# A change to a kernel

A Trainium2 kernel in Tile for eight cores. Each change is traced through the code before it is run; then its result is given, and at the end why.

## The inputs

From the reference program:

~~~python
D_MODEL = 1024
BATCH = 1
SEQ = 2048
DEPTH = 1
CHUNK = 64
MIX_WIDTH = D_MODEL
ATTN_WIDTH = MIX_WIDTH // 2
SGU_WIDTH = MIX_WIDTH - ATTN_WIDTH
HEAD_DIM = 64
N_HEADS = ATTN_WIDTH // HEAD_DIM
KV_HEADS = 2
GQA_GROUP = N_HEADS // KV_HEADS
WINDOW = 128
WINDOW_CHUNKS = WINDOW // CHUNK
ROPE_THETA = 10000.0
SGU_BLOCK = 128
SGU_GROUPS = 4
SGU_GROUP_DIM = SGU_WIDTH // SGU_GROUPS
Q_DIM = N_HEADS * HEAD_DIM
KV_DIM = KV_HEADS * HEAD_DIM
IN_DIM = Q_DIM + 2 * KV_DIM + 2 * SGU_WIDTH
D_FF = int(math.ceil((8 * D_MODEL / 3) / 256) * 256)
NORM_EPS = 1e-6
NEG_INF = -1e30
kernel_name = "hymba_swa_sink_gmlp_sandwich_block"
_drawn_inputs = setup_float32
def setup_float32(seed: int = 0) -> dict:
    key = jax.random.key(0)
    ks = jax.random.split(key, 18)
    f32 = jnp.float32
    def gain(k, n):
        return 1.0 + 0.05 * jax.random.normal(k, (DEPTH, n), f32)
    return {
        "x": jax.random.normal(ks[0], (BATCH, SEQ, D_MODEL), f32),
        "norm_mix_pre": gain(ks[1], D_MODEL),
        "norm_mix_post": gain(ks[2], D_MODEL),
        "w_in": jax.random.normal(ks[3], (DEPTH, D_MODEL, IN_DIM), f32) * D_MODEL ** -0.5,
        "attn_sinks": 0.5 * jax.random.normal(ks[4], (DEPTH, N_HEADS), f32),
        "sgu_ln_g": gain(ks[5], SGU_WIDTH),
        "sgu_ln_b": 0.02 * jax.random.normal(ks[6], (DEPTH, SGU_WIDTH), f32),
        "sgu_w": jax.random.normal(ks[7], (DEPTH, SGU_GROUPS, SGU_BLOCK, SGU_BLOCK), f32) * SGU_BLOCK ** -0.5,
        "sgu_b": 1.0 + 0.1 * jax.random.normal(ks[8], (DEPTH, SGU_GROUPS, SGU_BLOCK), f32),
        "norm_out_attn": gain(ks[9], ATTN_WIDTH),
        "norm_out_sgu": gain(ks[10], SGU_WIDTH),
        "w_out": jax.random.normal(ks[11], (DEPTH, MIX_WIDTH, D_MODEL), f32) * MIX_WIDTH ** -0.5,
        "norm_ffn_pre": gain(ks[12], D_MODEL),
        "norm_ffn_post": gain(ks[13], D_MODEL),
        "w_gate": jax.random.normal(ks[14], (DEPTH, D_MODEL, D_FF), f32) * D_MODEL ** -0.5,
        "w_up": jax.random.normal(ks[15], (DEPTH, D_MODEL, D_FF), f32) * D_MODEL ** -0.5,
        "w_down": jax.random.normal(ks[16], (DEPTH, D_FF, D_MODEL), f32) * D_FF ** -0.5,
    }
def setup_float32(seed=0):
    import zlib
    import numpy as np
    out = dict(_drawn_inputs(seed))
    spreads = {}
    factors = {'attn_sinks': 8.0, 'sgu_ln_g': 3.015, 'sgu_ln_b': 7.019}
    for name, (base, spread) in spreads.items():
        noise = np.random.default_rng([zlib.crc32(name.encode()), seed]).standard_normal(out[name].shape)
        drawn = base * np.exp(spread * noise) if base else spread * noise
        out[name] = __import__('jax').numpy.asarray(drawn.astype(out[name].dtype))
    for name, factor in factors.items():
        out[name] = (out[name] * factor).astype(out[name].dtype)
    return out
def setup_inputs():
    return {k: jnp.asarray(v).astype(jnp.bfloat16) for k, v in setup_float32(0).items()}
~~~

## The kernel

This version passes the check below. Parts that the changes do not touch are left out, as marked.

~~~python
import contextlib
import ml_dtypes
import numpy as np
import concourse.bass as bass
import concourse.tile as tile
from concourse import mybir
from concourse.libnrt import (
    PhysicalAddress,
    get_dma_mask_from_physical,
    logical_to_physical_core_id,
)
BF = mybir.dt.bfloat16
F32 = mybir.dt.float32
AF = mybir.ActivationFunctionType
ALU = mybir.AluOpType
AX = mybir.AxisListType
D = 1024
FF = 2816
NFF = FF // 128
EPS = 1e-6
POOL = mybir.EngineType.Pool
SP = mybir.EngineType.SP
def input_shard_spec():
    return {}
def _tables():
    pos = np.maximum(np.arange(-64, 2048), 0).astype(np.float32)
    inv = (1.0 / (np.float32(10000.0) ** (np.arange(0, 64, 2, dtype=np.float32) / np.float32(64)))).astype(np.float32)
    ang = pos[:, None] * inv[None, :]
    c, s = np.cos(ang), np.sin(ang)
    mask = np.zeros((2112, 1), np.float32)
    mask[64:192] = -1e30
    return np.concatenate([c, -s, s, mask], axis=1).astype(ml_dtypes.bfloat16)
def kernel(tc, ins, outs):
    nc = tc.nc
    out = outs[0]
    x = ins["x"][0]
    def kview(name):
        return ins[name][0].rearrange("(k p) n -> p k n", p=128)
    w_in, w_out, w_gate, w_up, w_down = map(kview, ("w_in", "w_out", "w_gate", "w_up", "w_down"))
    tbl = nc.inline_tensor(_tables(), name="ropetbl")
    idt = nc.inline_tensor(np.eye(128).astype(ml_dtypes.bfloat16), name="identtbl")
    indt = nc.inline_tensor(np.kron(np.eye(4), np.ones((1, 128))).astype(ml_dtypes.bfloat16), name="indtbl")
    pid = nc.sync.partition_id()
    with contextlib.ExitStack() as es_:
        cp = es_.enter_context(tc.sbuf_pool(name="const", bufs=1))
        wp = es_.enter_context(tc.sbuf_pool(name="wring", bufs=10))
        ap_ = es_.enter_context(tc.sbuf_pool(name="acts", bufs=2))
        sm = es_.enter_context(tc.sbuf_pool(name="small", bufs=2))
        mmp = es_.enter_context(tc.psum_pool(name="mm", bufs=6))
        tpp = es_.enter_context(tc.psum_pool(name="tp", bufs=2))
        def mm():
            return mmp.tile([128, 512], F32, name="mm", tag="mm")
        at = mm
        def tp():
            return tpp.tile([128, 8, 128], BF, name="tp", tag="tp")
        ident = cp.tile([128, 128], BF, name="ident")
        nc.scalar.dma_start(ident[:], idt[:, :])
        gpre = cp.tile([8, 128], BF, name="gpre")
        nc.gpsimd.dma_start(gpre[:], ins["norm_mix_pre"][0].rearrange("(r c) -> r c", c=128))
        prow = cp.tile([24, 128], BF, name="prow")
        for (nm, lo, n) in (("norm_ffn_pre", 0, 8), ("norm_out_attn", 8, 4), ("norm_out_sgu", 12, 4),
                            ("norm_ffn_post", 16, 8)):
            nc.gpsimd.dma_start(prow[lo:lo + n, :], ins[nm][0].rearrange("(r c) -> r c", c=128))
        sinkb = cp.tile([128, 8], BF, name="sinkb")
        nc.gpsimd.dma_start(sinkb[:], ins["attn_sinks"][0:1, :].to_broadcast([128, 8]))
        wq2 = [wp.tile([128, 4096], BF, name="w", tag="w") for _ in range(2)]
        wq4 = [w[:, 0:3072].rearrange("p (k n) -> p k n", n=768) for w in wq2]
        wqkv = [wq4[k // 4][:, k % 4, :] for k in range(8)]
        def qload(eng, k0, k1):
            eng.dma_start(wq4[k0 // 4][:, k0 % 4:k0 % 4 + k1 - k0, :], w_in[:, k0:k1, 0:768])
        qload(nc.scalar, 0, 1)
        xt = [ap_.tile([128, D], BF, name=f"x{t}", tag=f"x{t}", bufs=1) for t in range(2)]
        for c0 in (0, 512):
            nc.sync.dma_start(xt[0][:, c0:c0 + 512], x[bass.ds(pid * 256, 128), c0:c0 + 512])
        qload(nc.sync, 1, 2)
        qload(nc.sync, 2, 4)
        qload(nc.sync, 4, 6)
        xh = ap_.tile([64, D], BF, name="xh", tag="xh", bufs=1)
        nc.sync.dma_start(xh[:], x[bass.ds((pid * 256 + 1984) % 2048, 64), :])
        qload(nc.sync, 6, 8)
        cs2 = cp.tile([128, 2, 97], BF, name="cs2")
        nc.sync.dma_start(cs2[:], tbl[bass.ds(pid * 256 + 64, 256), :].rearrange("(t p) c -> p t c", p=128))
        nc.sync.dma_start(xt[1][:], x[bass.ds(pid * 256 + 128, 128), :])
        csh = cp.tile([64, 97], BF, name="csh")
        nc.sync.dma_start(csh[:], tbl[bass.ds(pid * 256, 64), :])
        cs = [cs2[:, 0, :], cs2[:, 1, :], csh[:]]
        def wload(src, k0, k1, c0, c1):
            w = wp.tile([128, 4096], BF, name="w", tag="w")
            n = c1 - c0
            v = w[:, 0:(k1 - k0) * n].rearrange("p (k n) -> p k n", n=n)
            nc.sync.dma_start(v, src[:, k0:k1, c0:c1])
            return v
        def bload(name, n):
            t_ = cp.tile([128, n], BF, name=name + "_b")
            nc.sync.dma_start(t_[:], ins[name][0:1, :].to_broadcast([128, n]))
            return t_
        wv = wload(w_in, 0, 8, 1280, 1792)
        sw = cp.tile([128, 4, 128], BF, name="sw")
# ... lines 99 to 101 left out
        bl = cp.tile([36, 128], BF, name="bl")
        br = cp.tile([36, 512], BF, name="br")
        ind = cp.tile([4, 512], BF, name="ind")
        lnb4 = cp.tile([4, 512], BF, name="lnb4")
# ... lines 106 to 114 left out
        mhalf = cp.tile([128, 1], F32, name="mhalf")
        nc.vector.memset(mhalf[:], -0.5)
        epst = cp.tile([128, 1], F32, name="epst")
        nc.vector.memset(epst[:], EPS)
        dummy = cp.tile([128, 1], F32, name="dummy")
        nc.scalar.activation(dummy[:], mhalf[:], AF.Exp)
        wz = cp.tile([128, 512], BF, name="wz")
        nc.vector.memset(wz[:], 0.0)
        def keep_warm(n):
            pz = mm()
            for i in range(n):
                nc.tensor.matmul(pz[:], wz[:, 0:128], wz[:], start=True, stop=True)
        keep_warm(6)
        ones64 = cp.tile([128, 64], BF, name="ones64")
        nc.gpsimd.memset(ones64[:], 1.0)
        def rstd_from(a, b=None, np_=128):
            r = sm.tile([128, 1], F32, name="rstd", tag="rstd", bufs=12)
            ms = sm.tile([128, 1], F32, name="ms", tag="ms", bufs=8)
            nc.gpsimd.tensor_scalar(ms[0:np_], a, EPS, 1.0, ALU.add, ALU.mult)
            if b is not None:
                nc.gpsimd.tensor_scalar(ms[0:np_], b, ms[0:np_], 1.0, ALU.add, ALU.mult)
            nc.gpsimd.tensor_tensor(r[0:np_], ms[0:np_], mhalf[0:np_], ALU.pow)
            return r
        def meansq(in_, n, np_=128, total=None):
            junk = sm.tile([128, D], BF, name="junk", tag="junk", bufs=1)
            s = sm.tile([128, 1], F32, name="ssq", tag="ssq", bufs=8)
            nc.scalar.activation(junk[0:np_, 0:n], in_, AF.Square, scale=float((total or n) ** -0.5), accum_out=s[0:np_])
            return s
        es_.enter_context(tc.manual_schedule(engines={mybir.EngineType.PE, mybir.EngineType.Activation, POOL, mybir.EngineType.DVE}))
        xT = cp.tile([128, 8, 320], BF, name="xT")
        rs = [None, None, None]
        def xnorm(src, n, idx):
            rs[idx] = rstd_from(meansq(src[:], D, n)[0:n], None, n)
        def xT_scalar(p, off, ks):
            for k in ks:
                nc.scalar.activation(xT[:, k, off:off + 128], p[:, k, :], AF.Copy, scale=gx[:, k:k + 1])
        def xT_vector(p, off, n, a, b):
            nc.vector.tensor_tensor(xT[:, a:b, off:off + n], p[:, a:b, 0:n],
                                    gx[:, a:b].unsqueeze(2).to_broadcast([128, b - a, n]), ALU.mult)
        def xtrans(p, src, n, ks):
            for k in ks:
                nc.tensor.transpose(p[:, k, 0:n], src[0:n, k * 128:(k + 1) * 128], ident[0:n, 0:n])
        pkv2 = mm()
        pq, pkv = [None, None], [pkv2[:, 0:256], pkv2[:, 256:512]]
        def qkv(t, ks):
            if pq[t] is None:
                pq[t] = mm()
            for k in ks:
                lhs = xT[:, k, 64 + 128 * t:192 + 128 * t]
                nc.tensor.matmul(pkv[t], lhs, wqkv[k][:, 512:768], start=k == 0, stop=k == 7)
                nc.tensor.matmul(pq[t][:], lhs, wqkv[k][:, 0:512], start=k == 0, stop=k == 7)
        kT = cp.tile([128, 320], BF, name="kT")
        hk = ap_.tile([64, 128], BF, name="hk", bufs=1)
        Vw = [cp.tile([128, 2, 65], BF, name=f"Vw{i}", tag=f"Vw{i}") for i in range(4)]
        qT = [None, None]
        mixT = [ap_.tile([128, 8, 128], BF, name="mixT") for _ in range(2)]
        hT = cp.tile([128, 8, 256], BF, name="hT")
        hff = cp.tile([128, NFF, 256], BF, name="hff")
        x2 = [None, None]
        def rope(src, c, n, nh, m1, m2):
            cosb = c[0:n, 0:32].unsqueeze(1).to_broadcast([n, 2 * nh, 32])
            nsin = c[0:n, 32:64].unsqueeze(1).to_broadcast([n, nh, 32])
            psin = c[0:n, 64:96].unsqueeze(1).to_broadcast([n, nh, 32])
            s4 = src.rearrange("p (h a d) -> p h a d", a=2, d=32)
            m4 = m2.rearrange("p (h a d) -> p h a d", a=2, d=32)
            nc.vector.tensor_tensor(m4[:, :, 0, :], s4[:, :, 1, :], nsin, ALU.mult)
            nc.vector.tensor_tensor(m4[:, :, 1, :], s4[:, :, 0, :], psin, ALU.mult)
            nc.vector.tensor_tensor(m1.rearrange("p (h d) -> p h d", d=32), src.rearrange("p (h d) -> p h d", d=32), cosb, ALU.mult)
        def halo_mm():
            p = mm()
            for k in range(8):
                nc.tensor.matmul(p[0:64, 0:256], xT[:, k, 0:64], wqkv[k][:, 512:768], start=k == 0, stop=k == 7)
                if k == 1:
                    yield "m0"
            yield "mm"
            hn = ap_.tile([64, 256], BF, name="hn", bufs=1)
            nc.scalar.activation(hn[:], p[0:64, 0:256], AF.Copy, scale=rs[2][0:64])
            nc.gpsimd.tensor_copy(Vw[0][0:64, :, 0:64], hn[:, 128:256].rearrange("p (g d) -> p g d", d=64))
            yield "hn"
            hm1 = ap_.tile([64, 128], BF, name="hm1", tag="hm1", bufs=3)
            hm2 = ap_.tile([64, 128], BF, name="hm2", tag="hm2", bufs=3)
            rope(hn[:, 0:128], cs[2], 64, 2, hm1[:], hm2[:])
            nc.vector.tensor_tensor(hk[:], hm1[:], hm2[:], ALU.add)
            yield "hk"
        def attn_chain(t):
            qn = ap_.tile([128, 640], BF, name="qn")
            kv = pkv[t][:, 128:256].rearrange("p (g d) -> p g d", d=64)
            if t == 0:
                nc.scalar.activation(qn[:, 512:640], pkv[t][:, 0:128], AF.Copy, scale=rs[t][:])
                nc.scalar.activation(Vw[1][:, :, 0:64], kv, AF.Copy, scale=rs[t][:])
            nc.vector.tensor_scalar(qn[:, 0:512], pq[t][:], rs[t][:], None, ALU.mult)
            if t == 1:
                nc.vector.tensor_scalar(qn[:, 512:640], pkv[t][:, 0:128], rs[t][:], None, ALU.mult)
                nc.vector.tensor_scalar(Vw[3][:, :, 0:64], kv, rs[t][:], None, ALU.mult)
            yield "evac"
            m1 = ap_.tile([128, 640], BF, name="m1")
            m2 = ap_.tile([128, 640], BF, name="m2")
            rope(qn[:], cs[t], 128, 10, m1[:], m2[:])
            yield "rope1"
            qr = ap_.tile([128, 5, 2, 64], BF, name="qr")
            nc.vector.tensor_tensor(qr[:, 4].rearrange("p g d -> p (g d)"), m1[:, 512:640], m2[:, 512:640], ALU.add)
            nc.vector.tensor_tensor(qr[:, 0:4].rearrange("p j g d -> p g j d"),
                                    m1[:, 0:512].rearrange("p (g j d) -> p g j d", g=2, d=64),
                                    m2[:, 0:512].rearrange("p (g j d) -> p g j d", g=2, d=64), ALU.add)
            nc.gpsimd.tensor_copy(Vw[2 * t][64:128, :, 0:64], Vw[2 * t + 1][0:64, :, 0:64])
            if t == 0:
                nc.gpsimd.tensor_copy(Vw[2][0:64, :, 0:64], Vw[1][64:128, :, 0:64])
            yield "rope"
            p = tp()
            for j in (4, 0, 1, 2, 3):
                nc.tensor.transpose(p[:, j, :], qr[:, j].rearrange("p g d -> p (g d)"), ident[:])
            yield "tq"
            nc.vector.tensor_copy(kT[:, 64 + 128 * t:192 + 128 * t], p[:, 4, :])
            q_ = ap_.tile([128, 4, 128], BF, name="qT")
            nc.vector.tensor_copy(q_[:], p[:, 0:4, :])
            yield "qT"
            if t == 0:
                ph = tp()
                nc.tensor.transpose(ph[:, 0, 0:64], hk[:], ident[0:64, 0:64])
                nc.vector.tensor_copy(kT[:, 0:64], ph[:, 0, 0:64])
                yield "hT"
            es = sm.tile([128, 8], F32, name="es")
            pss, nbs = [], []
            for g in range(2):
                ps = at()[:].rearrange("p (j k) -> p j k", j=4)
                for j in range(4):
                    for c in range(2):
                        masked = t == 0 and c == 0
                        if masked:
                            nc.tensor.matmul(ps[0:64, j, :], ones64[64 * g:64 * g + 64], mkb[64 * g:64 * g + 64], start=True, stop=False)
                        nc.tensor.matmul(ps[64 * c:64 * c + 64, j, :],
                                         q_[64 * g:64 * g + 64, j, 64 * c:64 * c + 64],
                                         kT[64 * g:64 * g + 64, 128 * t + 64 * c:128 * t + 64 * c + 128],
                                         start=not masked, stop=True)
                pss.append(ps)
                yield f"score{g}"
            for g in range(2):
                mx = sm.tile([128, 4], F32, name="mx", bufs=4)
                nc.vector.tensor_reduce(mx[:], pss[g], AX.X, ALU.max)
                nb = sm.tile([128, 4], F32, name="nb", bufs=4)
# ... lines 255 to 260 left out
            for g in range(2):
                pb = ap_.tile([128, 4, 128], BF, name="pb")
# ... lines 263 to 268 left out
            for g in range(2):
# ... lines 270 to 272 left out
                pt_ = ap_.tile([128, 4, 128], BF, name="pT")
# ... lines 274 to 276 left out
            a = ap_.tile([128, 512], BF, name="a", tag="a", bufs=4)
            pas = []
            for g in range(2):
                pa = at()[:, 0:260].rearrange("p (j d) -> p j d", d=65)
                for j in range(4):
                    for c in range(2):
                        nc.tensor.matmul(pa[64 * c:64 * c + 64, j, :], pT[g][:, j, 64 * c:64 * c + 64],
                                         Vw[2 * t + c][:, g, :], start=True, stop=True)
                pas.append(pa)
                yield f"pv{g}"
            dens = [sm.tile([128, 4], F32, name="den", bufs=4) for _ in range(2)]
# ... lines 288 to 305 left out
        def sgu_chain(t):
            def proj(p, w, ks):
                for k in ks:
                    nc.tensor.matmul(p[:], xT[:, k, 64 + 128 * t:192 + 128 * t], w[:, k, :], start=k == 0, stop=k == 7)
            pv = mm()
            for i in range(4):
                proj(pv, wv, range(2 * i, 2 * i + 2))
                yield f"v{i}"
            gv = ap_.tile([128, 512], BF, name="gv", tag="gv")
            nc.scalar.activation(gv[:], pv[:], AF.Gelu, scale=rs[t][:])
            yield "gv"
            def gstats():
                st = sm.tile([128, 6], F32, name="bst")
                nc.vector.bn_stats(st[:], gv[:])
                mv = sm.tile([128, 2], F32, name="mv")
                nc.vector.bn_aggr(mv[:], st[:])
                return mv, rstd_from(mv[:, 1:2])
            if t == 0:
                mv, r = gstats()
                yield "gst"
            pu = mm()
            proj(pu, wu, range(4))
            yield "u0"
            proj(pu, wu, range(4, 8))
            yield "u1"
            if t == 1:
                mv, r = gstats()
                yield "gst"
            gu = ap_.tile([128, 512], BF, name="gu", tag="a", bufs=4)
            nc.scalar.activation(gu[:], pu[:], AF.Gelu, scale=rs[t][:])
            yield "gu"
            nc.vector.tensor_scalar(gv[:], gv[:], mv[:, 0:1], r[:], ALU.subtract, ALU.mult)
            nc.vector.tensor_tensor(gv[:], gv[:], lng[:], ALU.mult)
            yield "ln"
            pg = at()
            nc.tensor.matmul(pg[:], bl[:], br[:], start=True, stop=False)
            for g in range(4):
                nc.tensor.matmul(pg[:, 128 * g:128 * g + 128], swT[:, g, :], gv[:, 128 * g:128 * g + 128], start=False, stop=g == 3)
            yield "gate"
            s = ap_.tile([128, 512], BF, name="s")
            nc.vector.tensor_tensor(s[:], pg[:], gu[:], ALU.mult)
            yield "smul"
            r = rstd_from(meansq(s[:], 512)[:])
            yield "snorm"
            nc.vector.tensor_scalar(s[:], s[:], r[:], None, ALU.mult)
            yield "ssc"
            p = tp()
            for k in range(4):
                nc.tensor.transpose(p[:, k, :], s[:, 128 * k:128 * k + 128], ident[:])
            nc.vector.tensor_tensor(mixT[t][:, 4:8, :], p[:, 0:4, :], gfull[:, 12:16, :], ALU.mult)
            yield "sT"
        def post_stats(pm, n, gain):
            s = meansq(pm[:], 512, total=D)
            y = ap_.tile([128, 512], BF, name="y", bufs=3)
            nc.vector.tensor_tensor(y[:], pm[:], gain[:, 512 * n:512 * n + 512], ALU.mult)
            return s, y
        def post_apply(y, r, res, dst, n):
            sl = slice(512 * n, 512 * n + 512)
            nc.vector.scalar_tensor_tensor(dst[:, sl], y[:], r[:], res[:, sl], ALU.mult, ALU.add)
        def out_chain(t):
            pm = [mm(), mm()]
            def half(n, k0, k1):
                for k in range(k0, k1):
                    nc.tensor.matmul(pm[n][:], mixT[t][:, k, :], wo[k // 4][:, k % 4, 512 * n:512 * n + 512],
                                     start=k == 0, stop=k == 7)
            ss, ys = [], []
            for (n, q) in (((0, 0), (1, 0), (0, 1), (1, 1))):
                half(n, 4 * q, 4 * q + 4)
                if q == 1:
                    ss.append(meansq(pm[n][:], 512, total=D))
                if n == 1 and q == 1:
                    r = rstd_from(ss[0][:], ss[1][:])
                yield f"o{n}{q}"
                if q == 1:
                    y = ap_.tile([128, 512], BF, name="y", bufs=3)
                    nc.vector.tensor_tensor(y[:], pm[n][:], gpm[:, 512 * n:512 * n + 512], ALU.mult)
                    ys.append(y)
                    yield f"y{n}"
            xx = ap_.tile([128, D], F32, name="x2")
            x2[t] = xx
            sq = []
            for n in range(2):
                post_apply(ys[n], r, xt[t], xx, n)
                sq.append(meansq(xx[:, 512 * n:512 * n + 512], 512, total=D))
                if n == 1:
                    r = rstd_from(sq[0][:], sq[1][:])
                yield f"x2{n}"
            h = ap_.tile([128, D], BF, name="h", tag="h")
            nc.scalar.activation(h[:, 704:1024], xx[:, 704:1024], AF.Copy, scale=r[:])
            for (a_, b_) in ((0, 512), (512, 704)):
                nc.vector.tensor_scalar(h[:, a_:b_], xx[:, a_:b_], r[:], None, ALU.mult)
            yield "hs"
            for n in range(2):
                p = tp()
                for k in range(4 * n, 4 * n + 4):
                    nc.tensor.transpose(p[:, k, :], h[:, 128 * k:128 * k + 128], ident[:])
                nc.vector.tensor_tensor(hT[:, 4 * n:4 * n + 4, 128 * t:128 * t + 128], p[:, 4 * n:4 * n + 4, :],
                                        gfull[:, 4 * n:4 * n + 4, :], ALU.mult)
                yield f"h{n}"
        pgt = tp()
        nc.tensor.transpose(pgt[:, 0, 0:8], gpre[:], ident[0:8, 0:8])
        gx = cp.tile([128, 8], F32, name="gx")
        nc.vector.tensor_copy(gx[:], pgt[:, 0, 0:8])
        for i in range(4):
            nc.gpsimd.memset(Vw[i][:, :, 64:65], 1.0)
        oh = cp.tile([128, 4, 36], BF, name="oh")
# ... lines 412 to 414 left out
        mkb = cp.tile([128, 128], BF, name="mkb")
        nc.gpsimd.memset(mkb[:], 0.0)
        swT = cp.tile([128, 4, 128], BF, name="swT")
        nc.gpsimd.memset(swT[64:128, :, 0:64], 0.0)
        px = [tp(), tp()]
        xtrans(px[0], xt[0], 128, range(4))
        xtrans(px[1], xt[0], 128, range(4, 8))
        for a_ in (0, 2):
            xT_vector(px[0], 64, 128, a_, a_ + 2)
        xT_scalar(px[1], 64, range(4, 8))
        xnorm(xt[0], 128, 0)
        keep_warm(2)
        qkv(0, range(6))
        pgt2 = tp()
        nc.tensor.transpose(pgt2[:, 0, 0:24], prow[:], ident[0:24, 0:24])
        gcol = cp.tile([128, 24], BF, name="gcol")
        nc.vector.tensor_copy(gcol[:], pgt2[:, 0, 0:24])
        gfull = cp.tile([128, 16, 128], BF, name="gfull")
        def spread(a_):
            nc.gpsimd.tensor_copy(gfull[:, a_:a_ + 4, :], gcol[:, a_:a_ + 4].unsqueeze(2).to_broadcast([128, 4, 128]))
        spread(8)
        px = tp()
        xtrans(px, xh, 64, range(8))
        xT_vector(px, 0, 64, 0, 8)
        xnorm(xh, 64, 2)
        qkv(0, range(6, 8))
        A, B = attn_chain(0), attn_chain(1)
        SA, SB = sgu_chain(0), sgu_chain(1)
        OA, OB = out_chain(0), out_chain(1)
        def go(ch, *names):
            for name in names:
                got = next(ch)
                assert got == name, (got, name)
        go(A, "evac")
        nsink = cp.tile([128, 8], F32, name="nsink")
        nc.gpsimd.tensor_scalar(nsink[:], sinkb[:], -1.0, None, ALU.mult)
        mcol = cp.tile([128, 1], F32, name="mcol")
        nc.gpsimd.tensor_copy(mcol[:], cs2[:, 0, 96:97])
        nc.gpsimd.tensor_scalar(mkb[:, 0:64], mkb[:, 0:64], mcol[:], None, ALU.add)
        go(A, "rope1", "rope")
        H = halo_mm()
        go(H, "m0")
        px = tp()
        xtrans(px, xt[1], 128, range(8))
        xT_scalar(px, 192, range(4))
        go(H, "mm", "hn")
        xT_scalar(px, 192, range(4, 8))
        go(H, "hk")
        qkv(1, range(2))
        go(A, "tq", "qT")
        xnorm(xt[1], 128, 1)
        qkv(1, range(2, 3))
        go(A, "hT")
        qkv(1, range(3, 4))
        go(A, "score0", "score1", "max0", "max1", "exp0", "exp1")
        qkv(1, range(4, 8))
        go(B, "evac")
        swp = tp()
        for g in range(4):
            nc.tensor.transpose(swp[:, g, :], sw[:, g, :], ident[:])
        nc.vector.tensor_copy(swT[:, :, 64:128], swp[:, 0:4, 64:128])
        nc.vector.tensor_copy(swT[0:64, :, 0:64], swp[0:64, 0:4, 0:64])
# ... lines 477 to 480 left out
        for a_ in (12, 0, 4):
# ... lines 482 to 531 left out
        def ffn(j, wg, wu_, jj, lo, hi):
            flip[0] += 1
            p = at() if flip[0] % 3 else mm()
            n = hi - lo
            pg, pu = p[:, 0:n], p[:, 256:256 + n]
            for (pp, w) in ((pg, wg), (pu, wu_)):
                for k in range(8):
                    nc.tensor.matmul(pp, w[:, k, 128 * jj:128 * jj + 128], hT[:, k, lo:hi], start=k == 0, stop=k == 7)
            s = ap_.tile([128, 256], BF, name="silu", bufs=3)
            nc.scalar.activation(s[:, 0:n], pg, AF.Silu)
            nc.vector.tensor_tensor(hff[:, j, lo:hi], pu, s[:, 0:n], ALU.mult)
# ... lines 543 to 564 left out
        for c in range(2):
            g_ = cp.tile([128, 512], F32, name=f"x2g{c}", tag=f"x2g{c}")
            nc.sync.dma_start(g_[:], x2[1][64 * c:64 * c + 64, :])
            x2g.append(g_)
        rx = cp.tile([128, 14336], BF, name="rx")
        rxs = [rx[:, 3584 * n:3584 * n + 3584].rearrange("p (r f) -> p r f", f=512) for n in range(2)]
        rh = [rx[:, 7168 + 1792 * i:7168 + 1792 * i + 1792].rearrange("p (r f) -> p r f", f=256) for i in range(4)]
        rxs += rh[0:2] + [rh[2 + h][64 * u:64 * u + 64] for h in range(2) for u in range(2)]
        ova = out[0].rearrange("(r t p) (n f) -> t n p r f", t=2, p=128, n=2)
        ovb = out[0].rearrange("(r t c q) (n h f) -> t c h q n r f", t=2, c=2, q=64, n=2, h=2)
        ones4 = ones64[:, 0:4]
        gt = gcol[:, 16:24].rearrange("p (n i) -> p i n", n=2)
        with tc.collective(replica_groups=[list(range(8))], shared_outs=[rx[:]], sems=8) as cc:
            def ship(pieces):
                for arm in tc.SwitchCoreId([POOL, SP], n=512):
                    node = arm.logical - arm.logical % 8
                    rank = arm.logical % 8
                    odd = arm.node_id_4
                    phys = [logical_to_physical_core_id(node % 128 + i, odd, trn_type="TRN2") for i in range(8)]
                    for (i, src, store) in pieces:
                        sem = cc.sems[i]
                        if rank:
                            pa = PhysicalAddress.from_phys(phys[0])
                            cc.remote_dma(rxs[i][:, rank - 1, :], src, remote_sem=sem,
                                          pid=pa.pnc, routing_id=arm.pa.rid,
                                          dma_engine_mask=get_dma_mask_from_physical(arm.pa.phys, phys[0]))
                        else:
                            if i == 0:
                                cc.wait_entry_barrier(synchronizes=[rx[:]])
                            inc = sum(bin(get_dma_mask_from_physical(phys[q], phys[0])).count("1") for q in range(1, 8))
                            store(nc.gpsimd, 0, 1, src.unsqueeze(1))
                            cc.wait_inc(sem, inc, acquire=[rxs[i]])
                            store(nc.sync, 1, 8, rxs[i])
            def store_a(n):
                def st(eng, r0, r1, src):
                    eng.dma_start(ova[0, n][:, r0:r1, :], src)
                return st
            def store_b(c, h, p0, p1):
                def st(eng, r0, r1, src):
                    eng.dma_start(ovb[1, c, h].rearrange("q n r f -> (q n) r f")[p0:p1, r0:r1, :], src)
                return st
            nc.scalar.activation(dummy[:], epst[:], AF.Sqrt)
            sy = []
# ... lines 608 to 615 left out
            for c in range(2):
                q0, q1 = 64 * c, 64 * c + 64
                pss, yt = mm(), tp()
                oc = ap_.tile([128, 512], BF, name="oc", tag="gv")
                def post(c, i, sq, y, pss, yt, oc):
# ... lines 621 to 626 left out
                    ms = sm.tile([128, 1], F32, name="ms", tag="ms", bufs=8)
                    nc.scalar.activation(ms[:], pss[:, 0:1], AF.Sqrt, bias=epst[:])
                    r = sm.tile([128, 1], F32, name="rstd", tag="rstd", bufs=12)
# ... lines 630 to 637 left out
                for i in range(4):
                    last = c == 1 and i == 3
                    sq = ap_.tile([128, 2, 64, 2], BF, name="sq", tag="silu", bufs=3)
                    y = ap_.tile([128, 64, 2], BF, name="yT", tag="hm2", bufs=3)
# ... lines 642 to 652 left out
                    if c == 0 and i == 0:
                        o = ap_.tile([128, D], BF, name="o", tag="h")
# ... lines 655 to 662 left out
~~~

## The check

Each version is built for the chip and then run in the instruction-level simulator with its race detector on. The run must end, and the outputs must be finite and agree with the reference within bounds. A version can fail by a data race, a semaphore race, a deadlock, NaN or inf, wrong values, a read of memory that it has not written, or a refusal by the build. The simulator fills memory that was never written with NaN and refuses most reads of bytes that still belong to an earlier tile. Tile gives a tile its slot at its first write; tiles of one tag take their slots in the order in which the code first writes them, while other ready work may be reordered; a deadlock over slots is found when the kernel is built.

## Change 1, to the kernel above

~~~diff
--- before.py
+++ after.py
@@ -21,14 +21,14 @@
 POOL = mybir.EngineType.Pool
 SP = mybir.EngineType.SP
 def input_shard_spec():
-    return {}
+    return {"x": (None, ("core_a", "core_b", "hbm"), None)}
 def _tables():
-    pos = np.maximum(np.arange(-64, 2048), 0).astype(np.float32)
+    pos = np.arange(2048).astype(np.float32)
     inv = (1.0 / (np.float32(10000.0) ** (np.arange(0, 64, 2, dtype=np.float32) / np.float32(64)))).astype(np.float32)
     ang = pos[:, None] * inv[None, :]
     c, s = np.cos(ang), np.sin(ang)
-    mask = np.zeros((2112, 1), np.float32)
-    mask[64:192] = -1e30
+    mask = np.zeros((2048, 1), np.float32)
+    mask[0:128] = -1e30
     return np.concatenate([c, -s, s, mask], axis=1).astype(ml_dtypes.bfloat16)
 def kernel(tc, ins, outs):
     nc = tc.nc
@@ -40,7 +40,6 @@
     tbl = nc.inline_tensor(_tables(), name="ropetbl")
     idt = nc.inline_tensor(np.eye(128).astype(ml_dtypes.bfloat16), name="identtbl")
     indt = nc.inline_tensor(np.kron(np.eye(4), np.ones((1, 128))).astype(ml_dtypes.bfloat16), name="indtbl")
-    pid = nc.sync.partition_id()
     with contextlib.ExitStack() as es_:
         cp = es_.enter_context(tc.sbuf_pool(name="const", bufs=1))
         wp = es_.enter_context(tc.sbuf_pool(name="wring", bufs=10))
@@ -56,7 +55,7 @@
         ident = cp.tile([128, 128], BF, name="ident")
         nc.scalar.dma_start(ident[:], idt[:, :])
         gpre = cp.tile([8, 128], BF, name="gpre")
-        nc.gpsimd.dma_start(gpre[:], ins["norm_mix_pre"][0].rearrange("(r c) -> r c", c=128))
+        nc.scalar.dma_start(gpre[:], ins["norm_mix_pre"][0].rearrange("(r c) -> r c", c=128))
         prow = cp.tile([24, 128], BF, name="prow")
         for (nm, lo, n) in (("norm_ffn_pre", 0, 8), ("norm_out_attn", 8, 4), ("norm_out_sgu", 12, 4),
                             ("norm_ffn_post", 16, 8)):
@@ -71,19 +70,16 @@
         qload(nc.scalar, 0, 1)
         xt = [ap_.tile([128, D], BF, name=f"x{t}", tag=f"x{t}", bufs=1) for t in range(2)]
         for c0 in (0, 512):
-            nc.sync.dma_start(xt[0][:, c0:c0 + 512], x[bass.ds(pid * 256, 128), c0:c0 + 512])
+            nc.sync.dma_start(xt[0][:, c0:c0 + 512], x[128:256, c0:c0 + 512])
         qload(nc.sync, 1, 2)
         qload(nc.sync, 2, 4)
+        nc.sync.dma_start(xt[1][:], x[0:128, :])
         qload(nc.sync, 4, 6)
-        xh = ap_.tile([64, D], BF, name="xh", tag="xh", bufs=1)
-        nc.sync.dma_start(xh[:], x[bass.ds((pid * 256 + 1984) % 2048, 64), :])
         qload(nc.sync, 6, 8)
+        pid = nc.sync.partition_id()
         cs2 = cp.tile([128, 2, 97], BF, name="cs2")
-        nc.sync.dma_start(cs2[:], tbl[bass.ds(pid * 256 + 64, 256), :].rearrange("(t p) c -> p t c", p=128))
-        nc.sync.dma_start(xt[1][:], x[bass.ds(pid * 256 + 128, 128), :])
-        csh = cp.tile([64, 97], BF, name="csh")
-        nc.sync.dma_start(csh[:], tbl[bass.ds(pid * 256, 64), :])
-        cs = [cs2[:, 0, :], cs2[:, 1, :], csh[:]]
+        nc.sync.dma_start(cs2[:], tbl[bass.ds(pid * 256, 256), :].rearrange("(t p) c -> p t c", p=128))
+        cs = [cs2[:, 1, :], cs2[:, 0, :]]
         def wload(src, k0, k1, c0, c1):
             w = wp.tile([128, 4096], BF, name="w", tag="w")
             n = c1 - c0
@@ -124,7 +120,7 @@
             pz = mm()
             for i in range(n):
                 nc.tensor.matmul(pz[:], wz[:, 0:128], wz[:], start=True, stop=True)
-        keep_warm(6)
+        keep_warm(4)
         ones64 = cp.tile([128, 64], BF, name="ones64")
         nc.gpsimd.memset(ones64[:], 1.0)
         def rstd_from(a, b=None, np_=128):
@@ -141,8 +137,8 @@
             nc.scalar.activation(junk[0:np_, 0:n], in_, AF.Square, scale=float((total or n) ** -0.5), accum_out=s[0:np_])
             return s
         es_.enter_context(tc.manual_schedule(engines={mybir.EngineType.PE, mybir.EngineType.Activation, POOL, mybir.EngineType.DVE}))
-        xT = cp.tile([128, 8, 320], BF, name="xT")
-        rs = [None, None, None]
+        xT = cp.tile([128, 8, 256], BF, name="xT")
+        rs = [None, None]
         def xnorm(src, n, idx):
             rs[idx] = rstd_from(meansq(src[:], D, n)[0:n], None, n)
         def xT_scalar(p, off, ks):
@@ -154,84 +150,90 @@
         def xtrans(p, src, n, ks):
             for k in ks:
                 nc.tensor.transpose(p[:, k, 0:n], src[0:n, k * 128:(k + 1) * 128], ident[0:n, 0:n])
-        pkv2 = mm()
-        pq, pkv = [None, None], [pkv2[:, 0:256], pkv2[:, 256:512]]
+        pq, pkv = [mm(), None], [mm(), mm()]
+        def proj_q(t, k):
+            nc.tensor.matmul(pq[t][:], xT[:, k, 128 * t:128 * t + 128], wqkv[k][:, 0:512], start=k == 0, stop=k == 7)
+        def proj_kv(t, k):
+            nc.tensor.matmul(pkv[t][:, 0:256], xT[:, k, 128 * t:128 * t + 128], wqkv[k][:, 512:768], start=k == 0, stop=k == 7)
         def qkv(t, ks):
-            if pq[t] is None:
-                pq[t] = mm()
             for k in ks:
-                lhs = xT[:, k, 64 + 128 * t:192 + 128 * t]
-                nc.tensor.matmul(pkv[t], lhs, wqkv[k][:, 512:768], start=k == 0, stop=k == 7)
-                nc.tensor.matmul(pq[t][:], lhs, wqkv[k][:, 0:512], start=k == 0, stop=k == 7)
+                proj_kv(t, k)
+                proj_q(t, k)
+        def kv_b(ks):
+            for k in ks:
+                proj_kv(1, k)
+        def q_b(ks):
+            if pq[1] is None:
+                pq[1] = mm()
+            for k in ks:
+                proj_q(1, k)
         kT = cp.tile([128, 320], BF, name="kT")
-        hk = ap_.tile([64, 128], BF, name="hk", bufs=1)
+        hk = ap_.tile([128, 128], BF, name="hk", bufs=1)
         Vw = [cp.tile([128, 2, 65], BF, name=f"Vw{i}", tag=f"Vw{i}") for i in range(4)]
         qT = [None, None]
         mixT = [ap_.tile([128, 8, 128], BF, name="mixT") for _ in range(2)]
         hT = cp.tile([128, 8, 256], BF, name="hT")
         hff = cp.tile([128, NFF, 256], BF, name="hff")
         x2 = [None, None]
-        def rope(src, c, n, nh, m1, m2):
+        def rope(src, c, n, nh, m1, m2, eng=nc.vector):
             cosb = c[0:n, 0:32].unsqueeze(1).to_broadcast([n, 2 * nh, 32])
             nsin = c[0:n, 32:64].unsqueeze(1).to_broadcast([n, nh, 32])
             psin = c[0:n, 64:96].unsqueeze(1).to_broadcast([n, nh, 32])
             s4 = src.rearrange("p (h a d) -> p h a d", a=2, d=32)
             m4 = m2.rearrange("p (h a d) -> p h a d", a=2, d=32)
-            nc.vector.tensor_tensor(m4[:, :, 0, :], s4[:, :, 1, :], nsin, ALU.mult)
-            nc.vector.tensor_tensor(m4[:, :, 1, :], s4[:, :, 0, :], psin, ALU.mult)
-            nc.vector.tensor_tensor(m1.rearrange("p (h d) -> p h d", d=32), src.rearrange("p (h d) -> p h d", d=32), cosb, ALU.mult)
-        def halo_mm():
-            p = mm()
-            for k in range(8):
-                nc.tensor.matmul(p[0:64, 0:256], xT[:, k, 0:64], wqkv[k][:, 512:768], start=k == 0, stop=k == 7)
-                if k == 1:
-                    yield "m0"
-            yield "mm"
-            hn = ap_.tile([64, 256], BF, name="hn", bufs=1)
-            nc.scalar.activation(hn[:], p[0:64, 0:256], AF.Copy, scale=rs[2][0:64])
-            nc.gpsimd.tensor_copy(Vw[0][0:64, :, 0:64], hn[:, 128:256].rearrange("p (g d) -> p g d", d=64))
-            yield "hn"
-            hm1 = ap_.tile([64, 128], BF, name="hm1", tag="hm1", bufs=3)
-            hm2 = ap_.tile([64, 128], BF, name="hm2", tag="hm2", bufs=3)
-            rope(hn[:, 0:128], cs[2], 64, 2, hm1[:], hm2[:])
-            nc.vector.tensor_tensor(hk[:], hm1[:], hm2[:], ALU.add)
-            yield "hk"
+            eng.tensor_tensor(m4[:, :, 0, :], s4[:, :, 1, :], nsin, ALU.mult)
+            eng.tensor_tensor(m4[:, :, 1, :], s4[:, :, 0, :], psin, ALU.mult)
+            eng.tensor_tensor(m1.rearrange("p (h d) -> p h d", d=32), src.rearrange("p (h d) -> p h d", d=32), cosb, ALU.mult)
+        def keys_b():
+            hn = ap_.tile([128, 128], BF, name="hn", bufs=1)
+            nc.scalar.activation(hn[:], pkv[1][:, 0:128], AF.Copy, scale=rs[1][:])
+            nc.scalar.activation(Vw[1][:, :, 0:64], pkv[1][:, 128:256].rearrange("p (g d) -> p g d", d=64), AF.Copy, scale=rs[1][:])
+            hm1 = ap_.tile([128, 128], BF, name="hm1", tag="hm1", bufs=3)
+            hm2 = ap_.tile([128, 128], BF, name="hm2", tag="hm2", bufs=3)
+            rope(hn[:], cs[1], 128, 2, hm1[:], hm2[:], nc.gpsimd)
+            nc.gpsimd.tensor_tensor(hk[:], hm1[:], hm2[:], ALU.add)
+            nc.gpsimd.tensor_copy(Vw[2][0:64, :, 0:64], Vw[1][64:128, :, 0:64])
+            nc.gpsimd.tensor_copy(Vw[0][64:128, :, 0:64], Vw[1][0:64, :, 0:64])
         def attn_chain(t):
-            qn = ap_.tile([128, 640], BF, name="qn")
-            kv = pkv[t][:, 128:256].rearrange("p (g d) -> p g d", d=64)
+            u = 1 - t
+            nh = 10 if t == 0 else 8
+            w = 64 * nh
+            qn = ap_.tile([128, w], BF, name="qn", tag=f"qn{t}", bufs=1)
             if t == 0:
+                kv = pkv[0][:, 128:256].rearrange("p (g d) -> p g d", d=64)
+                nc.scalar.activation(qn[:, 0:256], pq[t][:, 0:256], AF.Copy, scale=rs[t][:])
                 nc.scalar.activation(qn[:, 512:640], pkv[t][:, 0:128], AF.Copy, scale=rs[t][:])
-                nc.scalar.activation(Vw[1][:, :, 0:64], kv, AF.Copy, scale=rs[t][:])
-            nc.vector.tensor_scalar(qn[:, 0:512], pq[t][:], rs[t][:], None, ALU.mult)
-            if t == 1:
-                nc.vector.tensor_scalar(qn[:, 512:640], pkv[t][:, 0:128], rs[t][:], None, ALU.mult)
-                nc.vector.tensor_scalar(Vw[3][:, :, 0:64], kv, rs[t][:], None, ALU.mult)
+                nc.vector.tensor_scalar(qn[:, 256:512], pq[t][:, 256:512], rs[t][:], None, ALU.mult)
+                nc.scalar.activation(Vw[3][:, :, 0:64], kv, AF.Copy, scale=rs[t][:])
+            else:
+                nc.vector.tensor_scalar(qn[:], pq[t][:], rs[t][:], None, ALU.mult)
             yield "evac"
-            m1 = ap_.tile([128, 640], BF, name="m1")
-            m2 = ap_.tile([128, 640], BF, name="m2")
-            rope(qn[:], cs[t], 128, 10, m1[:], m2[:])
+            m1 = ap_.tile([128, w], BF, name="m1", tag=f"m1{t}", bufs=1)
+            m2 = ap_.tile([128, w], BF, name="m2", tag=f"m2{t}", bufs=1)
+            rope(qn[:], cs[t], 128, nh, m1[:], m2[:])
             yield "rope1"
-            qr = ap_.tile([128, 5, 2, 64], BF, name="qr")
-            nc.vector.tensor_tensor(qr[:, 4].rearrange("p g d -> p (g d)"), m1[:, 512:640], m2[:, 512:640], ALU.add)
+            qr = ap_.tile([128, nh // 2, 2, 64], BF, name="qr", tag=f"qr{t}", bufs=1)
+            if t == 0:
+                nc.vector.tensor_tensor(qr[:, 4].rearrange("p g d -> p (g d)"), m1[:, 512:640], m2[:, 512:640], ALU.add)
             nc.vector.tensor_tensor(qr[:, 0:4].rearrange("p j g d -> p g j d"),
                                     m1[:, 0:512].rearrange("p (g j d) -> p g j d", g=2, d=64),
                                     m2[:, 0:512].rearrange("p (g j d) -> p g j d", g=2, d=64), ALU.add)
-            nc.gpsimd.tensor_copy(Vw[2 * t][64:128, :, 0:64], Vw[2 * t + 1][0:64, :, 0:64])
             if t == 0:
-                nc.gpsimd.tensor_copy(Vw[2][0:64, :, 0:64], Vw[1][64:128, :, 0:64])
+                nc.gpsimd.tensor_copy(Vw[2][64:128, :, 0:64], Vw[3][0:64, :, 0:64])
             yield "rope"
             p = tp()
-            for j in (4, 0, 1, 2, 3):
+            for j in ((4, 0, 1, 2, 3) if t == 0 else range(4)):
                 nc.tensor.transpose(p[:, j, :], qr[:, j].rearrange("p g d -> p (g d)"), ident[:])
             yield "tq"
-            nc.vector.tensor_copy(kT[:, 64 + 128 * t:192 + 128 * t], p[:, 4, :])
+            if t == 0:
+                nc.vector.tensor_copy(kT[:, 192:320], p[:, 4, :])
             q_ = ap_.tile([128, 4, 128], BF, name="qT")
             nc.vector.tensor_copy(q_[:], p[:, 0:4, :])
             yield "qT"
             if t == 0:
                 ph = tp()
-                nc.tensor.transpose(ph[:, 0, 0:64], hk[:], ident[0:64, 0:64])
-                nc.vector.tensor_copy(kT[:, 0:64], ph[:, 0, 0:64])
+                nc.tensor.transpose(ph[:, 0, :], hk[:], ident[:])
+                nc.vector.tensor_copy(kT[:, 64:192], ph[:, 0, :])
                 yield "hT"
             es = sm.tile([128, 8], F32, name="es")
             pss, nbs = [], []
@@ -239,12 +241,12 @@
                 ps = at()[:].rearrange("p (j k) -> p j k", j=4)
                 for j in range(4):
                     for c in range(2):
-                        masked = t == 0 and c == 0
+                        masked = t == 1 and c == 0
                         if masked:
                             nc.tensor.matmul(ps[0:64, j, :], ones64[64 * g:64 * g + 64], mkb[64 * g:64 * g + 64], start=True, stop=False)
                         nc.tensor.matmul(ps[64 * c:64 * c + 64, j, :],
                                          q_[64 * g:64 * g + 64, j, 64 * c:64 * c + 64],
-                                         kT[64 * g:64 * g + 64, 128 * t + 64 * c:128 * t + 64 * c + 128],
+                                         kT[64 * g:64 * g + 64, 128 * u + 64 * c:128 * u + 64 * c + 128],
                                          start=not masked, stop=True)
                 pss.append(ps)
                 yield f"score{g}"
@@ -281,7 +283,7 @@
                 for j in range(4):
                     for c in range(2):
                         nc.tensor.matmul(pa[64 * c:64 * c + 64, j, :], pT[g][:, j, 64 * c:64 * c + 64],
-                                         Vw[2 * t + c][:, g, :], start=True, stop=True)
+                                         Vw[2 * u + c][:, g, :], start=True, stop=True)
                 pas.append(pa)
                 yield f"pv{g}"
             dens = [sm.tile([128, 4], F32, name="den", bufs=4) for _ in range(2)]
@@ -306,7 +308,7 @@
         def sgu_chain(t):
             def proj(p, w, ks):
                 for k in ks:
-                    nc.tensor.matmul(p[:], xT[:, k, 64 + 128 * t:192 + 128 * t], w[:, k, :], start=k == 0, stop=k == 7)
+                    nc.tensor.matmul(p[:], xT[:, k, 128 * t:128 * t + 128], w[:, k, :], start=k == 0, stop=k == 7)
             pv = mm()
             for i in range(4):
                 proj(pv, wv, range(2 * i, 2 * i + 2))
@@ -402,6 +404,32 @@
                 nc.vector.tensor_tensor(hT[:, 4 * n:4 * n + 4, 128 * t:128 * t + 128], p[:, 4 * n:4 * n + 4, :],
                                         gfull[:, 4 * n:4 * n + 4, :], ALU.mult)
                 yield f"h{n}"
+        rx = cp.tile([128, 14336], BF, name="rx")
+        rxs = [rx[:, 3584 * n:3584 * n + 3584].rearrange("p (r f) -> p r f", f=512) for n in range(2)]
+        rh = [rx[:, 7168 + 1792 * i:7168 + 1792 * i + 1792].rearrange("p (r f) -> p r f", f=256) for i in range(4)]
+        rxs += rh[0:2] + [rh[2 + h][64 * u:64 * u + 64] for h in range(2) for u in range(2)]
+        halo = cp.tile([128, 192], BF, name="halo")
+        cc = es_.enter_context(tc.collective(replica_groups=[list(range(8))], shared_outs=[rx[:], halo[:]], sems=9))
+        def cores(arm):
+            node = arm.logical - arm.logical % 8
+            phys = [logical_to_physical_core_id(node % 128 + i, arm.node_id_4, trn_type="TRN2") for i in range(8)]
+            return arm.logical % 8, phys
+        def halo_send():
+            for arm in tc.SwitchCoreId([POOL], n=512):
+                rank, phys = cores(arm)
+                to = phys[(rank + 1) % 8]
+                pa = PhysicalAddress.from_phys(to)
+                for (dst, src) in ((halo[:, 0:64], kT[:, 256:320]),
+                                   (halo[0:64, 64:192].rearrange("p (g d) -> p g d", d=64), Vw[3][64:128, :, 0:64])):
+                    cc.remote_dma(dst, src, remote_sem=cc.sems[8], pid=pa.pnc, routing_id=arm.pa.rid,
+                                  dma_engine_mask=get_dma_mask_from_physical(arm.pa.phys, to))
+        def halo_recv():
+            for arm in tc.SwitchCoreId([POOL], n=512):
+                rank, phys = cores(arm)
+                mask = get_dma_mask_from_physical(phys[(rank - 1) % 8], phys[rank])
+                cc.wait_inc(cc.sems[8], 2 * bin(mask).count("1"), acquire=[halo[:]])
+            nc.gpsimd.tensor_copy(kT[:, 0:64], halo[:, 0:64])
+            nc.gpsimd.tensor_copy(Vw[0][0:64, :, 0:64], halo[0:64, 64:192].rearrange("p (g d) -> p g d", d=64))
         pgt = tp()
         nc.tensor.transpose(pgt[:, 0, 0:8], gpre[:], ident[0:8, 0:8])
         gx = cp.tile([128, 8], F32, name="gx")
@@ -420,11 +448,16 @@
         xtrans(px[0], xt[0], 128, range(4))
         xtrans(px[1], xt[0], 128, range(4, 8))
         for a_ in (0, 2):
-            xT_vector(px[0], 64, 128, a_, a_ + 2)
-        xT_scalar(px[1], 64, range(4, 8))
+            xT_vector(px[0], 0, 128, a_, a_ + 2)
+        xT_scalar(px[1], 0, range(4, 8))
         xnorm(xt[0], 128, 0)
         keep_warm(2)
-        qkv(0, range(6))
+        qkv(0, range(4))
+        px = tp()
+        xtrans(px, xt[1], 128, range(8))
+        xT_vector(px, 128, 128, 0, 4)
+        xT_scalar(px, 128, range(4, 8))
+        xnorm(xt[1], 128, 1)
         pgt2 = tp()
         nc.tensor.transpose(pgt2[:, 0, 0:24], prow[:], ident[0:24, 0:24])
         gcol = cp.tile([128, 24], BF, name="gcol")
@@ -433,11 +466,10 @@
         def spread(a_):
             nc.gpsimd.tensor_copy(gfull[:, a_:a_ + 4, :], gcol[:, a_:a_ + 4].unsqueeze(2).to_broadcast([128, 4, 128]))
         spread(8)
-        px = tp()
-        xtrans(px, xh, 64, range(8))
-        xT_vector(px, 0, 64, 0, 8)
-        xnorm(xh, 64, 2)
+        qkv(0, range(4, 6))
+        kv_b(range(6))
         qkv(0, range(6, 8))
+        kv_b(range(6, 8))
         A, B = attn_chain(0), attn_chain(1)
         SA, SB = sgu_chain(0), sgu_chain(1)
         OA, OB = out_chain(0), out_chain(1)
@@ -446,28 +478,21 @@
                 got = next(ch)
                 assert got == name, (got, name)
         go(A, "evac")
+        keys_b()
         nsink = cp.tile([128, 8], F32, name="nsink")
         nc.gpsimd.tensor_scalar(nsink[:], sinkb[:], -1.0, None, ALU.mult)
         mcol = cp.tile([128, 1], F32, name="mcol")
         nc.gpsimd.tensor_copy(mcol[:], cs2[:, 0, 96:97])
         nc.gpsimd.tensor_scalar(mkb[:, 0:64], mkb[:, 0:64], mcol[:], None, ALU.add)
         go(A, "rope1", "rope")
-        H = halo_mm()
-        go(H, "m0")
-        px = tp()
-        xtrans(px, xt[1], 128, range(8))
-        xT_scalar(px, 192, range(4))
-        go(H, "mm", "hn")
-        xT_scalar(px, 192, range(4, 8))
-        go(H, "hk")
-        qkv(1, range(2))
+        q_b(range(5))
         go(A, "tq", "qT")
-        xnorm(xt[1], 128, 1)
-        qkv(1, range(2, 3))
+        q_b(range(5, 7))
         go(A, "hT")
-        qkv(1, range(3, 4))
+        halo_send()
         go(A, "score0", "score1", "max0", "max1", "exp0", "exp1")
-        qkv(1, range(4, 8))
+        q_b(range(7, 8))
+        halo_recv()
         go(B, "evac")
         swp = tp()
         for g in range(4):
@@ -566,21 +591,14 @@
             g_ = cp.tile([128, 512], F32, name=f"x2g{c}", tag=f"x2g{c}")
             nc.sync.dma_start(g_[:], x2[1][64 * c:64 * c + 64, :])
             x2g.append(g_)
-        rx = cp.tile([128, 14336], BF, name="rx")
-        rxs = [rx[:, 3584 * n:3584 * n + 3584].rearrange("p (r f) -> p r f", f=512) for n in range(2)]
-        rh = [rx[:, 7168 + 1792 * i:7168 + 1792 * i + 1792].rearrange("p (r f) -> p r f", f=256) for i in range(4)]
-        rxs += rh[0:2] + [rh[2 + h][64 * u:64 * u + 64] for h in range(2) for u in range(2)]
         ova = out[0].rearrange("(r t p) (n f) -> t n p r f", t=2, p=128, n=2)
         ovb = out[0].rearrange("(r t c q) (n h f) -> t c h q n r f", t=2, c=2, q=64, n=2, h=2)
         ones4 = ones64[:, 0:4]
         gt = gcol[:, 16:24].rearrange("p (n i) -> p i n", n=2)
-        with tc.collective(replica_groups=[list(range(8))], shared_outs=[rx[:]], sems=8) as cc:
+        if True:
             def ship(pieces):
                 for arm in tc.SwitchCoreId([POOL, SP], n=512):
-                    node = arm.logical - arm.logical % 8
-                    rank = arm.logical % 8
-                    odd = arm.node_id_4
-                    phys = [logical_to_physical_core_id(node % 128 + i, odd, trn_type="TRN2") for i in range(8)]
+                    rank, phys = cores(arm)
                     for (i, src, store) in pieces:
                         sem = cc.sems[i]
                         if rank:
@@ -597,11 +615,11 @@
                             store(nc.sync, 1, 8, rxs[i])
             def store_a(n):
                 def st(eng, r0, r1, src):
-                    eng.dma_start(ova[0, n][:, r0:r1, :], src)
+                    eng.dma_start(ova[1, n][:, r0:r1, :], src)
                 return st
             def store_b(c, h, p0, p1):
                 def st(eng, r0, r1, src):
-                    eng.dma_start(ovb[1, c, h].rearrange("q n r f -> (q n) r f")[p0:p1, r0:r1, :], src)
+                    eng.dma_start(ovb[0, c, h].rearrange("q n r f -> (q n) r f")[p0:p1, r0:r1, :], src)
                 return st
             nc.scalar.activation(dummy[:], epst[:], AF.Sqrt)
             sy = []
~~~

### Trace

1. Hunks, in order.
- `input_shard_spec`: `x` becomes a shard; `x[128:256]` and `x[0:128]` imply 256 rows per core.
- `_tables`: 2112 rows become 2048; mask rows move from 64:192 to 0:128.
- Loads: `gpre` goes to the scalar queue; `xh` and `csh` go; `xt[0]` now holds the second half and `xt[1]` the first; `pid` is read later; `cs` is swapped.
- `keep_warm(4)`; `xT` 320 to 256 columns; `rs` has two entries.
- PSUM: `pkv` becomes two "mm" tiles; `proj_q`, `proj_kv`, `kv_b`, `q_b` are new.
- `rope` gets `eng`; `halo_mm` is replaced by `keys_b`; `attn_chain` is reindexed with `u = 1 - t` and per-t tags.
- `rx` moves up; `halo`, ninth semaphore, `cores`, `halo_send`, `halo_recv`.
- The schedule is reordered; `ship` uses `cores`; stores swap `t`.

2. Do the table and mask still match positions? Core r reads `tbl[pid * 256 : +256]`, so `cs2[:, 0]` holds positions 256r..256r+127 and `cs2[:, 1]` the next 128. `cs = [cs2[:, 1, :], cs2[:, 0, :]]` pairs chain 0 with `x[128:256]` and chain 1 with `x[0:128]`. For r = 7 the last row is 2047, in bounds. `mcol` reads `cs2[:, 0, 96:97]`: -1e30 on core 0, zero elsewhere. The matmul of 64 ones sums it to about -6.4e31, finite in fp32.
This assumes that shard order along ("core_a", "core_b", "hbm") equals `partition_id` order and `arm.logical % 8`. No printed line says so, and the Trainium skill does not say. It stays a risk.

3. Do key columns and value rows agree with the new halves? Layout of `kT`: 0:64 halo, 64:192 local tokens 0..127 (from `hk`), 192:320 tokens 128..255 (from chain 0).
- t = 0, u = 1, c = 0: columns 128:256, tokens 64..191, for queries 128..191. Value `Vw[2]`: rows 0:64 from `Vw[1][64:128]`, rows 64:128 from `Vw[3][0:64]`, the same tokens.
- t = 0, c = 1: columns 192:320 and `Vw[3]`.
- t = 1, u = 0, c = 0: columns 0:128 and `Vw[0]`, halo then tokens 0..63; `masked = t == 1 and c == 0` hits exactly this chunk.
- t = 1, c = 1: columns 64:192 and `Vw[1]`.
All consistent. The sent slice `kT[:, 256:320]` is tokens 192..255, and `Vw[3][64:128]` is the same tokens. Core 7 wraps to core 0, where the finite halo is masked.

4. Is each written before its read? `hk` is written by Pool in `keys_b`, then transposed at "hT", after which `kT[:, 64:192]` is copied; the first scores come after that. `kT[:, 192:320]` is copied in "qT". Columns 0:64 are written in `halo_recv`, and chain B's scores are traced after `go(B, "evac")`, later still. Column 64 of each `Vw` still gets its memset of 1.0. `rs[1]` comes from `xnorm(xt[1], 128, 1)`, ahead of `keys_b`.

5. Shapes and operands. For t = 1, `nh = 8`, `w = 512`: `cosb` is 16 x 32 = 512, `qr` has 4 blocks, `range(4)` transposes. For `hn`, `nh = 2`: `cosb` is 4 x 32 = 128. Pool reads `hn`, `cs2`, `hm1`, `hm2`, all SBUF; the PSUM reads of `pkv[1]` are by `nc.scalar.activation`. GpSimd touches no PSUM, as the Trainium skill's PSUM page demands. Every 64-partition start is 0 or 64.

6. Could interleaved projection groups destroy each other's accumulation? `qkv(0, range(4, 6))`, `kv_b(range(6))`, `qkv(0, range(6, 8))` leave three groups open. If `pkv` were still one bank, the start of group 1 would clear group 0's bits: by the PSUM page a first matmul clears the whole bank on its quadrants. The new line `[mm(), mm()]` gives each its own bank, and `pq[0]` a third. That closes it.

7. "mm" slots (6), in first-write order: pz, pz, `pkv[0]`, `pq[0]`, `pkv[1]`, `pq[1]`, score0, score1. Score0 takes the slot of a finished pz; score1 likewise. `pkv[0]` and `pq[0]` are released by A's evacuation, `pkv[1]` by `keys_b`. No PE instruction waits on something behind itself.
"tp" slots (2): pgt, px0, px1 (after `gx`), px for `xt[1]` (after px0's vector reads), pgt2 (after px1's scalar reads), A's p (after px), ph (after pgt2). Each releasing read is traced earlier than the waiting transpose. Later tp users in left-out lines are untouched.

8. Two engines in one bank: ACT reads `pq[t][:, 0:256]` and Vector reads 256:512; `px` is also read by both. These would collide if concurrent, but Tile orders same-bank accesses of two engines within a tensor. No missing order there.

9. Engine order over the new exchange. Pool: `keys_b` waits on ACT's `hn`; `halo_send` waits on `kT` (Vector, at "qT") and `Vw[3]` (ACT); `halo_recv` waits on the previous core. All eight cores send before receiving, and no send depends on a received byte, so the ring has no cycle among data. PE's `q_b(range(7, 8))` needs nothing from the halo.

10. Semaphore count. Two DMAs on `cc.sems[8]`, each masked by the pair's engines; the waiter expects `2 * bin(mask).count("1")`, with mask from `phys[(rank - 1) % 8]` to `phys[rank]`, the pair the sender uses. Rank 0: sender 7, and rank 7's `to` is `phys[0]`. The existing `inc` formula likewise counts mask bits once per DMA, including for 64-partition pieces. Waiting for the total of both means neither's partial completion can pass it, the hazard the DMA page describes. `sems=9` covers index 8; pieces use 0..5.

11. Can a remote write reach `halo` too early? `halo` has one tag in a bufs=1 pool and no local writer, it is in `shared_outs`, and it is read only after `acquire=[halo[:]]`. The send sources are never rewritten: `kT` later changes only in columns 0:64, `Vw[3]` not at all.
Senders call no `wait_entry_barrier`, either here or in `ship` for ranks 1 to 7, so sender readiness rests inside `remote_dma`. Rank 0 now sends before its later explicit `wait_entry_barrier(synchronizes=[rx[:]])`; whether a second wait is accepted is not shown. Unresolved, but no printed line makes it fail.

12. Space: `xh` loses 2048 bytes per partition, `xT` 1024, the chain buffers shrink, `halo` adds 384; a net decrease.

13. Outputs. Chain 0 ships with `ova[1, n]` (second 128 rows of each 256), chain 1 with `ovb[0, c, h]`. Residuals use `xt[t]`, matched to its chain. The gMLP projection uses `xT[:, k, 128 * t:...]`, 0:128 for chain 0, matching offset 0 in `xT_vector`/`xT_scalar`. `es_` closes `cc` before `manual_schedule` and the pools, as the nested `with` did.

14. Weighing. No printed line yields a certain fault. The riskiest new access is the remote write into `halo`, closed by `cc.wait_inc(cc.sems[8], 2 * ...)` with `acquire=[halo[:]]`. What remains is the entry barrier, the shard order and left-out lines. The forecast is a pass, with a barrier-related race or hang as the main alternative.

Verdict before the run: it passes the check (chance of passing: 70 in 100).

### Result

The version was refused by the build.

~~~text
AssertionError: expected contiguous dims after the partition dim: ap=[[130, 64], [65, 2], [1, 64]]
~~~

## Trying a fix

The build refused a remote DMA operand with `ap=[[130, 64], [65, 2], [1, 64]]`. `Vw[3]` is `[128, 2, 65]`, so a row has 130 elements; `Vw[3][64:128, :, 0:64]` takes 64 partitions, two groups 65 apart and 64 elements of each. A contiguous pair needs a step of 64, and the ones column makes it 65. The change's second source in `halo_send` set this off. Its destination has row 192 and step 64, so it is contiguous, as is the first pair, `halo[:, 0:64]` and `kT[:, 256:320]`. The repair must supply the same values without the gap. A dense `[64, 128]` tile filled by Pool does so, keeps the bytes, the DMA count and `halo_recv` as they are, and starts both sides at partition 0. No other printed remote operand has such a gap.

~~~diff
--- before.py
+++ after.py
@@ -415,5 +415,7 @@
             phys = [logical_to_physical_core_id(node % 128 + i, arm.node_id_4, trn_type="TRN2") for i in range(8)]
             return arm.logical % 8, phys
+        vsend = cp.tile([64, 128], BF, name="vsend")
         def halo_send():
+            nc.gpsimd.tensor_copy(vsend[:].rearrange("p (g d) -> p g d", d=64), Vw[3][64:128, :, 0:64])
             for arm in tc.SwitchCoreId([POOL], n=512):
                 rank, phys = cores(arm)
@@ -421,5 +423,5 @@
                 pa = PhysicalAddress.from_phys(to)
                 for (dst, src) in ((halo[:, 0:64], kT[:, 256:320]),
-                                   (halo[0:64, 64:192].rearrange("p (g d) -> p g d", d=64), Vw[3][64:128, :, 0:64])):
+                                   (halo[0:64, 64:192], vsend[:])):
                     cc.remote_dma(dst, src, remote_sem=cc.sems[8], pid=pa.pnc, routing_id=arm.pa.rid,
                                   dma_engine_mask=get_dma_mask_from_physical(arm.pa.phys, to))
~~~

Both sides of the second send are now one run of 128 elements per partition, so the message cannot recur there. Pool writes `vsend` before the arms and nothing rewrites it; the count on `cc.sems[8]` stays at two DMAs. `vsend` takes 256 bytes per partition, less than the change freed. Faults hidden so far may show: rank 0's later entry barrier, the ordering of the first remote writes, or the shard order. These keep the chance moderate. Chance of passing: 60 in 100.

The patched version passed the check.

The run confirms that sending a dense copy removes the refusal, and no second fault showed: neither rank 0's later entry barrier nor the shard order failed the check. The patched version was not run on a chip. The assertion names no instruction, so tying it to the send was an inference, which the pass bears out. The patch cures the fault for the check and keeps the whole exchange. It gives up only the direct send: one Pool copy and 256 bytes per partition are added. No further place to mend is printed.

## Why change 1 failed

The deciding rule, that an SBUF operand of `remote_dma` forms one run after its partition dim, comes from the assertion and the passing patch. They show it for the source; that a destination is held to it as well is an inference. Compute operands are not bound by it: the Pool copies in `keys_b` take the same slice shape and stand. Before the change no `Vw` tile was sent, because each core computed its halo from `xh`, and the printed remote destinations, `rxs[i][:, rank - 1, :]`, are single runs.

On a chip. The build refuses this version, so no program exists and nothing reaches a chip.

The trace in hindsight. Step 5 fails by omission. Its legality check covers the compute operands and closes with "Every 64-partition start is 0 or 64"; it never forms the access patterns of the new `remote_dma` operands. Step 3 handles `Vw[3][64:128]` only as tokens and drops `:, 0:64`, and step 10 counts the transfer's semaphore without its shape. Step 14's "No printed line yields a certain fault" is false: the second pair in `halo_send` is such a line.

Other slips: step 10 says "pieces use 0..5", but `rxs` has 2 + 2 + 4 = 8 entries and the earlier collective had `sems=8`, so indices 0 to 7 exist and 8 is still free. On the wait that steps 9 and 10 rely on: by default `wait_inc` only declares the count, and the two copies that read `halo` at the end of `halo_recv` wait for it.

The entry barrier left open in step 11 and the shard order in step 2 are unchanged in the patched version, which passed.

To carry over. When a change sends a tile slice by `remote_dma`, write out the [step, count] pairs of source and destination and check that the dims after the partition dim form one run; a slice that skips a padding column, such as 64 of 65, does not.
